# A change to a kernel

A Trainium2 kernel in Tile. Each change is traced through the code before it is run; then its result is given, and at the end why.

## The reference

~~~python
import math
import jax, jax.numpy as jnp
from jax import lax
import numpy as np
D_MODEL = 1024
BATCH = 1
SEQ = 1024
DEPTH = 2
N_A_LAYERS = max(1, DEPTH // 2)
N_B_LAYERS = DEPTH - N_A_LAYERS
A_HEADS = D_MODEL // 128
A_HEAD_DIM = 64
A_V_DIM = 2 * A_HEAD_DIM
A_QK_WIDTH = A_HEADS * 2 * A_HEAD_DIM
A_V_WIDTH = A_HEADS * A_V_DIM
LAMBDA_INIT_BASE = 0.8
LAMBDA_INIT_AMP = 0.6
LAMBDA_INIT_RATE = 0.3
ROPE_THETA = 500000.0
ROT_DIM = A_HEAD_DIM // 4
B_HEADS = D_MODEL // 64
B_HEAD_DIM = 64
B_WIDTH = B_HEADS * B_HEAD_DIM
D_FF = -(-8 * D_MODEL // (3 * 256)) * 256
Q_BLOCK = 128
EPS = 1e-6
kernel_name = 'yoco_diff_stickbreaking_trunk'
def rms_norm(x, g):
    x32 = x.astype(jnp.float32)
    y = x32 * lax.rsqrt(jnp.mean(x32 * x32, axis=-1, keepdims=True) + EPS)
    return (y * g.astype(jnp.float32)).astype(x.dtype)
def rope_tables(seq):
    pos = jnp.arange(seq, dtype=jnp.float32)
    inv_freq = ROPE_THETA ** (-jnp.arange(0, ROT_DIM, 2, dtype=jnp.float32) / ROT_DIM)
    ang = pos[:, None] * inv_freq[None, :]
    return jnp.cos(ang), jnp.sin(ang)
def apply_partial_rope(t, cos, sin):
    half = ROT_DIM // 2
    t1 = t[..., :half].astype(jnp.float32)
    t2 = t[..., half:ROT_DIM].astype(jnp.float32)
    r1 = t1 * cos - t2 * sin
    r2 = t2 * cos + t1 * sin
    return jnp.concatenate([r1.astype(t.dtype), r2.astype(t.dtype), t[..., ROT_DIM:]], axis=-1)
def to_blocks(t):
    b, h, s, d = t.shape
    return t.reshape(b, h, s // Q_BLOCK, Q_BLOCK, d).transpose(2, 0, 1, 3, 4)
def from_blocks(o):
    nb, b, h, qb, d = o.shape
    return o.transpose(1, 0, 3, 2, 4).reshape(b, nb * qb, h, d)
def diff_attention(h, w_qkv, w_o, lq1, lk1, lq2, lk2, subln_g, lambda_init, cos, sin):
    b, s, _ = h.shape
    qkv = h @ w_qkv
    q, k, v = jnp.split(qkv, [A_QK_WIDTH, 2 * A_QK_WIDTH], axis=-1)
    q = q.reshape(b, s, 2 * A_HEADS, A_HEAD_DIM).transpose(0, 2, 1, 3)
    k = k.reshape(b, s, 2 * A_HEADS, A_HEAD_DIM).transpose(0, 2, 1, 3)
    v = v.reshape(b, s, A_HEADS, A_V_DIM).transpose(0, 2, 1, 3)
    q = apply_partial_rope(q, cos, sin)
    k = apply_partial_rope(k, cos, sin)
    f32 = jnp.float32
    lam = (jnp.exp(jnp.sum(lq1.astype(f32) * lk1.astype(f32)))
           - jnp.exp(jnp.sum(lq2.astype(f32) * lk2.astype(f32))) + lambda_init)
    scale = A_HEAD_DIM ** -0.5
    kpos = jnp.arange(s)
    n_blocks = s // Q_BLOCK
    def block(args):
        qb, start = args
        sc = jnp.einsum('bhqd,bhkd->bhqk', qb, k).astype(f32) * scale
        qpos = start + jnp.arange(Q_BLOCK)
        mask = kpos[None, :] <= qpos[:, None]
        p = jax.nn.softmax(jnp.where(mask, sc, -jnp.inf), axis=-1)
        p = p.reshape(b, A_HEADS, 2, Q_BLOCK, s)
        a = p[:, :, 0] - lam * p[:, :, 1]
        return jnp.einsum('bhqk,bhkd->bhqd', a.astype(v.dtype), v)
    o = lax.map(block, (to_blocks(q), jnp.arange(n_blocks) * Q_BLOCK))
    o = from_blocks(o)
    o = rms_norm(o, subln_g) * (1.0 - lambda_init)
    return o.reshape(b, s, A_V_WIDTH).astype(h.dtype) @ w_o
def stick_breaking_attention(h, w_q, w_o, k, v):
    b, s, _ = h.shape
    q = (h @ w_q).reshape(b, s, B_HEADS, B_HEAD_DIM).transpose(0, 2, 1, 3)
    f32 = jnp.float32
    scale = B_HEAD_DIM ** -0.5
    kpos = jnp.arange(s)
    n_blocks = s // Q_BLOCK
    def block(args):
        qb, start = args
        z = jnp.einsum('bhqd,bhkd->bhqk', qb, k).astype(f32) * scale
        qpos = start + jnp.arange(Q_BLOCK)
        mask = kpos[None, :] < qpos[:, None]
        log_beta = jax.nn.log_sigmoid(z)
        log_1m = jnp.where(mask, jax.nn.log_sigmoid(-z), 0.0)
        between = lax.cumsum(log_1m, axis=3, reverse=True) - log_1m
        a = jnp.where(mask, jnp.exp(log_beta + between), 0.0)
        return jnp.einsum('bhqk,bhkd->bhqd', a.astype(v.dtype), v)
    o = lax.map(block, (to_blocks(q), jnp.arange(n_blocks) * Q_BLOCK))
    o = from_blocks(o).reshape(b, s, B_WIDTH)
    return o @ w_o
def swiglu(h, w_gate_up, w_down):
    gate, up = jnp.split(h @ w_gate_up, 2, axis=-1)
    return (jax.nn.silu(gate) * up) @ w_down
def setup_inputs(seed: int = 0) -> dict:
    key = jax.random.key(seed)
    ks = jax.random.split(key, 24)
    f32 = jnp.float32
    def w(k, shape, fan_in):
        return jax.random.normal(k, shape, f32) * (fan_in ** -0.5)
    def gain(k, shape):
        return 1.0 + 0.02 * jax.random.normal(k, shape, f32)
    return {
        'x': jax.random.normal(ks[0], (BATCH, SEQ, D_MODEL), f32),
        'a_w_qkv': w(ks[1], (N_A_LAYERS, D_MODEL, 2 * A_QK_WIDTH + A_V_WIDTH), D_MODEL),
        'a_w_o': w(ks[2], (N_A_LAYERS, A_V_WIDTH, D_MODEL), A_V_WIDTH),
        'a_lambda_q1': 0.1 * jax.random.normal(ks[3], (N_A_LAYERS, A_HEAD_DIM), f32),
        'a_lambda_k1': 0.1 * jax.random.normal(ks[4], (N_A_LAYERS, A_HEAD_DIM), f32),
        'a_lambda_q2': 0.1 * jax.random.normal(ks[5], (N_A_LAYERS, A_HEAD_DIM), f32),
        'a_lambda_k2': 0.1 * jax.random.normal(ks[6], (N_A_LAYERS, A_HEAD_DIM), f32),
        'a_subln_g': gain(ks[7], (N_A_LAYERS, A_V_DIM)),
        'kv_norm_g': gain(ks[8], (D_MODEL,)),
        'kv_w': w(ks[9], (D_MODEL, 2 * B_WIDTH), D_MODEL),
        'b_w_q': w(ks[10], (N_B_LAYERS, D_MODEL, B_WIDTH), D_MODEL),
        'b_w_o': w(ks[11], (N_B_LAYERS, B_WIDTH, D_MODEL), B_WIDTH),
        'mix_pre_g': gain(ks[12], (DEPTH, D_MODEL)),
        'mix_post_g': gain(ks[13], (DEPTH, D_MODEL)),
        'ffn_pre_g': gain(ks[14], (DEPTH, D_MODEL)),
        'ffn_post_g': gain(ks[15], (DEPTH, D_MODEL)),
        'ffn_w_gate_up': w(ks[16], (DEPTH, D_MODEL, 2 * D_FF), D_MODEL),
        'ffn_w_down': w(ks[17], (DEPTH, D_FF, D_MODEL), D_FF),
    }
def reference(x, a_w_qkv, a_w_o, a_lambda_q1, a_lambda_k1, a_lambda_q2, a_lambda_k2,
              a_subln_g, kv_norm_g, kv_w, b_w_q, b_w_o, mix_pre_g, mix_post_g,
              ffn_pre_g, ffn_post_g, ffn_w_gate_up, ffn_w_down):
    b, s, _ = x.shape
    cos, sin = rope_tables(s)
    shared_k = None
    shared_v = None
    for layer in range(DEPTH):
        h = rms_norm(x, mix_pre_g[layer])
        if layer < N_A_LAYERS:
            lambda_init = LAMBDA_INIT_BASE - LAMBDA_INIT_AMP * math.exp(-LAMBDA_INIT_RATE * layer)
            m = diff_attention(h, a_w_qkv[layer], a_w_o[layer],
                               a_lambda_q1[layer], a_lambda_k1[layer],
                               a_lambda_q2[layer], a_lambda_k2[layer],
                               a_subln_g[layer], lambda_init, cos, sin)
        else:
            if shared_k is None:
                kv = rms_norm(x, kv_norm_g) @ kv_w
                kk, vv = jnp.split(kv, 2, axis=-1)
                shared_k = kk.reshape(b, s, B_HEADS, B_HEAD_DIM).transpose(0, 2, 1, 3)
                shared_v = vv.reshape(b, s, B_HEADS, B_HEAD_DIM).transpose(0, 2, 1, 3)
            j = layer - N_A_LAYERS
            m = stick_breaking_attention(h, b_w_q[j], b_w_o[j], shared_k, shared_v)
        x = x + rms_norm(m, mix_post_g[layer])
        f = swiglu(rms_norm(x, ffn_pre_g[layer]), ffn_w_gate_up[layer], ffn_w_down[layer])
        x = x + rms_norm(f, ffn_post_g[layer])
    return x
_drawn_inputs = setup_inputs
def setup_inputs(seed=0):
    import zlib
    import numpy as np
    out = dict(_drawn_inputs(seed))
    spreads = {}
    factors = {'a_lambda_q2': 200.0, 'a_subln_g': 2.766, 'kv_norm_g': 98.169, 'ffn_post_g': 3.449}
    for name, (base, spread) in spreads.items():
        noise = np.random.default_rng([zlib.crc32(name.encode()), seed]).standard_normal(out[name].shape)
        drawn = base * np.exp(spread * noise) if base else spread * noise
        out[name] = __import__('jax').numpy.asarray(drawn.astype(out[name].dtype))
    for name, factor in factors.items():
        out[name] = (out[name] * factor).astype(out[name].dtype)
    return out
~~~

## The kernel

This version passes the check below. Parts that the changes do not touch are left out, as marked.

~~~python
import math
from collections import deque
from contextlib import ExitStack
import concourse.bass as bass
import concourse.tile as tile
from concourse import mybir
from concourse.masks import make_identity
from concourse._compat import with_exitstack
F32 = mybir.dt.float32
F32R = mybir.dt.float32r
BF16 = mybir.dt.bfloat16
AF = mybir.ActivationFunctionType
ALU = mybir.AluOpType
PSUM = bass.MemoryType.PSUM
DRAM = bass.MemoryType.DRAM
P = 128
T = 1024
D = 1024
NB = T // P
NC = D // P
EPS = 1e-6
A_HEADS = 8
B_PAIRS = 8
ROT = 16
NX = 7
D_FF = 2816
NF = D_FF // P
NEG = -1e30
LAMBDA_INIT = 0.8 - 0.6 * math.exp(-0.3 * 0)
PASSES = ((0, 0), (1, 0), (0, 1))
NE = 3
OPT_JOINT = [(7,), (0, 7), (0, 6, 7), (0, 1, 7), tuple(range(8)), (0, 5, 6, 7)]
OPT_GROUPS = [[2] * 9 + [4], [2] * 8 + [3, 3], [2] * 7 + [4, 4], [2] * 8 + [1, 2, 3], [1] + [2] * 9 + [3], [2] * 11]
OPT_WO = [[[3], [4], [5], [6, 7]], [[3], [4], [5], [6], [7]], [[3], [4], [5, 6], [7]], [[3, 4], [5], [6, 7]]]
OPT_PA0 = [[[0], [1], [2], [3]], [[0], [1], [2, 3]], [[0, 1], [2, 3]], [[0, 1], [2], [3]]]
PLAN = {
# ... lines 37 to 44 left out
def plan(k, d):
    return PLAN.get(k, d)
class Ev:
    def __init__(self, n=1):
        self.n, self.t, self.wait = n, 0.0, []
class Slots:
    def __init__(self, tiles=()):
        self.free = [(0.0, x) for x in tiles]
        self.wait = []
class Slot:
    def __init__(self, home, tile_):
        self.home, self.t = home, tile_
class Thread:
    def __init__(self, gen, prio, t, name):
        self.gen, self.prio, self.t, self.name = gen, prio, t, name
        self.seq, self.eng, self.r = 0, None, 0.0
class Weaver:
    LAT = dict(pe=0.2, act=0.17, dve=0.2, pool=0.16, sp=0.0)
    TICK, WARM = 10.24 / 3, 3060
    def __init__(self):
        self.clk = {e: 0.0 for e in self.LAT}
        self.pend = {e: [] for e in self.LAT}
        self.ready = deque()
        self.cur = None
        self.n = 0
        self.blocked = {}
        self.log = False
        self.tick, self.cols, self.warm = 0, 0, False
    def spawn(self, gen, prio, name=""):
        t = self.cur.t if self.cur else 0.0
        th = Thread(gen, prio, t, name)
        self.ready.append((th, None))
    def set(self, ev):
        ev.n -= 1
        ev.t = max(ev.t, self.cur.t)
        if ev.n == 0:
            for th in ev.wait:
                th.t, th.eng = max(th.t, ev.t), None
                self.blocked.pop(th, None)
                self.ready.append((th, None))
            ev.wait = []
    def put(self, *slots):
        for s in slots:
            home = s.home
            home.free.append((self.cur.t, s.t))
            self.serve(home)
    def give(self, home, tiles):
        for x in tiles:
            home.free.append((self.cur.t, x))
        while home.wait and home.free:
            if not self.serve(home):
                break
    def lend(self, src, dst, n, cut, book):
        for _ in range(n):
            s = yield ("acq", (src,))
            parts = cut(s.t)
            book.append((s, dst, parts))
            self.give(dst, parts)
    def unlend(self, book):
        for s, dst, parts in book:
            keep = [(t, x) for t, x in dst.free if not any(x is y for y in parts)]
            assert len(keep) == len(dst.free) - len(parts)
            dst.free = keep
            if s is not None:
                self.put(s)
# ... lines 110 to 122 left out
    def serve(self, home):
        home.wait = [w for w in home.wait if w[2][0]]
        if not home.wait or not home.free:
            return False
        k = min(range(len(home.wait)), key=lambda i: (home.wait[i][0].prio, home.wait[i][1]))
        th, _, live, homes = home.wait.pop(k)
        live[0] = False
        s = self.take(th, homes)
        self.blocked.pop(th, None)
        self.ready.append((th, s))
        return True
# ... lines 134 to 172 left out
    def pe_time(self, start, cost):
        cols, counted = cost
        k = int(start / self.TICK)
        if k != self.tick:
            self.warm = k == self.tick + 1 and self.cols >= self.WARM
            self.tick, self.cols = k, 0
        self.cols += counted
        return cols / (2372.0 if self.warm else 1200.0)
# ... lines 181 to 206 left out
def acq(*homes):
    return ("acq", homes)
def delay(t):
    return ("delay", t)
def PE(k, n=512):
    return ("pe", (k * n, k * n))
def PT(k):
    return ("pe", (k * 256, k * 128))
def ACT(n, extra=0):
    return ("act", (0.833 * n + 52 + 93 * extra) / 1e3)
def DVE(n, rate=1.04):
    return ("dve", (rate * n + 70) / 1e3)
def POOL(n, rate=0.86):
    return ("pool", (rate * n + 150) / 1e3)
def SP(x=0.62):
    return ("sp", x)
class InOrder:
    def __init__(self, tc, eng):
        self._tc, self._eng = tc, eng
    def __getattr__(self, name):
        f = getattr(self._eng, name)
        tc = self._tc
        def g(*a, **k):
            return tc.keep_in_program_order(f(*a, **k))
        return g
# ... lines 232 to 238 left out
):
    nc = tc.nc
    W = Weaver()
# ... lines 242 to 244 left out
    cpool = ctx.enter_context(tc.tile_pool(name="consts", bufs=1))
    psp = ctx.enter_context(tc.tile_pool(name="psum", bufs=1, space=PSUM))
    drp = ctx.enter_context(tc.tile_pool(name="scratch", bufs=1, space=DRAM))
    def tiles(pl, n, shape, dt, name):
        return [pl.tile(shape, dt, name=f"{name}{i}") for i in range(n)]
    ident = cpool.tile([P, P], F32, name="ident")
    make_identity(nc, ident)
    nhalf = cpool.tile([P, 4], F32, name="nhalf")
    pool.memset(nhalf, -0.5)
    small = Slots(tiles(cpool, 32, [P, 8], F32, "sm"))
    S_h = Slots(tiles(cpool, 8, [P, 4, 512], F32R, "hT"))
    S_w = Slots(tiles(cpool, 9, [P, 1024], F32R, "w"))
# ... lines 257 to 262 left out
    xd = [[drp.tile([P, D], F32, name=f"x{j}_{m}") for m in range(NB)] for j in range(3)]
    oA = drp.tile([D, T], F32, name="oA")
    oB = drp.tile([D, T], F32, name="oB")
    S_half, S_trx = Slots(), Slots()
    def halves(t):
        return [t[:, :512], t[:, 512:]]
    def whole(t):
        return [t]
    def f32(ap):
        return ap.bitcast(F32)
    class Ref:
        def __init__(self, slots, n):
            self.slots, self.n = slots, n
        def done(self):
            self.n -= 1
            if self.n == 0:
                W.put(*(self.slots() if callable(self.slots) else self.slots))
    jobs = []
    class Job:
        def __init__(self, srcs, gain=None, home=None, after=None, name=""):
            self.srcs, self.gain, self.home, self.after, self.name = srcs, gain, home, after, name
            self.ev, self.h, self.l = Ev(), None, None
            jobs.append(self)
# ... lines 286 to 349 left out
    def cview(t):
        return t.rearrange("p (c n) -> p c n", c=NC), 1024
    def col_job(src, gain=None, name=""):
        return Job([(src.rearrange("(c p) n -> p c n", p=P), cview)], gain=gain, name=name)
    def row_job(src, home=None, after=None, name=""):
        return Job([(src, lambda t: (t, 1024))], home=home, after=after, name=name)
    def rsq(ss, w, inv_n):
        yield DVE(w)
        dve.tensor_scalar(ss, ss, inv_n, EPS, op0=ALU.mult, op1=ALU.add)
        yield ("pool", 0.31 + 0.165 * w)
        pool.tensor_tensor(ss, ss, nhalf[:, :w], op=ALU.pow)
    class Hid:
        def __init__(self):
            self.tiles = [None, None]
            self.ev = [Ev() for _ in range(NB)]
            self.got = [Ev(), Ev()]
        def grab(self, th):
            s = []
            for _ in range(4):
                s.append((yield acq(S_h)))
            self.tiles[th] = s
            W.set(self.got[th])
        def ap(self, th, hl, c, lo=0, n=512):
            return self.tiles[th][hl * 2 + c // 4].t[:, c % 4, lo:lo + n]
        def put(self, th):
            W.put(*self.tiles[th])
    def to_hid(nm, v, hid, m, done):
        th, off = m // 4, (m % 4) * P
        yield hid.got[th]
        left = Ev(2)
        def evac(cg, bk):
            tpv = bk.t.rearrange("p (j t) -> p j t", j=4)
            dh = hid.tiles[th][cg].t[:, :, off:off + P]
            dl = hid.tiles[th][2 + cg].t[:, :, off:off + P]
            yield ACT(512)
            act.copy(dh, tpv)
            yield DVE(512)
            dve.tensor_tensor(dl, tpv, f32(dh), op=ALU.subtract)
            W.put(bk)
            W.set(left)
# ... lines 390 to 399 left out
    def transition(nm, m, parts, put_f, u, xsrc, gpost, gpre, xdst, hid, junk, done):
        xt = yield acq(S_trx, S_tr)
        yield SP(1.5)
        sp.dma_start(out=xt.t, in_=xsrc)
        ss = yield acq(small)
        own = yield acq(S_trx, S_tr)
        fg = own.t
# ... lines 407 to 409 left out
        def scale(j, f, f_ev):
            yield f_ev
            yield DVE(w)
            dve.tensor_tensor(fg[:, j * w:(j + 1) * w], f, gpost[:, j * w:(j + 1) * w], op=ALU.mult)
            W.set(scaled)
            W.set(read)
        def free():
            yield read
            put_f()
# ... lines 419 to 434 left out
        def store(cs):
            yield SP(1.5)
            sp.dma_start(out=xdst[:, cs], in_=xt.t[:, cs])
            yield delay(2.0)
            use.done()
# ... lines 440 to 463 left out
        W.put(ss)
        def fin():
            if own is not None:
                W.put(own)
            done()
        yield from to_hid(nm, u, hid, m, fin)
    hA, hFA, hB, hFB = Hid(), Hid(), Hid(), Hid()
    phase_done = {k: Ev() for k in ("A", "woA", "ffnA", "B", "woB", "ffnB")}
    proj_done = {k: Ev() for k in ("A", "B")}
    left_done = {k: Ev() for k in ("A", "B")}
    first_done = Ev()
    oA_ev = [[Ev(), Ev()] for _ in range(A_HEADS)]
    oB_ev = [[Ev() for _ in range(4)] for _ in range(B_PAIRS)]
    def phase_pool(name, side="left"):
        g = tc.tile_pool(name=name, bufs=1, side=side, reuse_waits="tile")
        return g, g.__enter__()
    def load_bcast(t, g, ev):
        yield SP(1.5)
        sp.dma_start(out=t, in_=g.partition_broadcast(P))
        yield delay(2.2)
        W.set(ev)
# ... lines 485 to 505 left out
    def bank_split(bk, dh, dl, n, scale=None, prio=None, lo=0):
        yield ACT(n, 0)
        if scale is None:
            act.copy(dh, bk)
            yield DVE(n)
            dve.tensor_tensor(dl, bk, f32(dh), op=ALU.subtract)
        else:
            act.activation(dh, bk, AF.Copy, scale=scale)
            yield DVE(n)
            dve.scalar_tensor_tensor(dl, bk, scale, f32(dh), op0=ALU.mult, op1=ALU.subtract)
    def stack(home, lo_src, hi_src, out_):
        for s in range(2):
            X = yield acq(home)
            own, oth = slice(s * 64, s * 64 + 64), slice((1 - s) * 64, (1 - s) * 64 + 64)
            for dst, src in ((X.t[own], lo_src), (X.t[oth], hi_src)):
                yield SP()
                sp.dma_start(out=f32(dst), in_=f32(src[own]))
            out_(s, X)
        yield delay(2.4)
    def score_mms(bk, X, Y, L, i, w):
        q0 = (i % 4) * P
        pe.matmul(bk[:, :w], X.t[:, q0:q0 + P], Y.t[:, :w], start=True, stop=False)
        pe.matmul(bk[:, :w], X.t[:, q0:q0 + P], L.t[:, :w], start=False, stop=True)
    def put_chunk(o, c, src, scale):
        oh, ol = o.t
        yield ACT(128, 1 if scale is not None else 0)
        if scale is None:
            act.copy(oh[:, c], src)
        else:
            act.activation(oh[:, c], src, AF.Copy, scale=scale)
        yield DVE(128)
        if scale is None:
            dve.tensor_tensor(ol[:, c], src, f32(oh[:, c]), op=ALU.subtract)
        else:
            dve.scalar_tensor_tensor(ol[:, c], src, scale, f32(oh[:, c]), op0=ALU.mult, op1=ALU.subtract)
    def pair_view(t):
        v = t.rearrange("p a b -> p (a b)").rearrange("p (h c n) -> p h c n", h=2, c=NC)
        return v[:, 0], v[:, 1]
    class Early:
        def __init__(self):
            self.sl = [None] * NB
            self.got = [Ev() for _ in range(NX)]
            self.ev7 = [Ev() for _ in range(NX)]
            self.put7 = [Ev() for _ in range(NX)]
            self.ev = [Ev() for _ in range(NB)]
            self.own = [None] * NB
# ... lines 552 to 577 left out
        yield st.l_ev
        for m in range(4, NX):
            e.sl[m] = s = yield acq(st.S_o)
            W.spawn(fill(m, s), plan("p.fill" + nm, 5), f"fill{m}")
    jobsA = []
    gA = cpool.tile([P, NC], F32, name="gA")
    gA_ev = Ev()
    rsA = cpool.tile([P, NB], F32, name="rsA")
    rs_ev = [Ev() for _ in range(NB)]
    def load_gA():
        with nc.allow_non_contiguous_dma(reason="gain columns"):
            yield SP()
            sp.dma_start(out=gA, in_=mix_pre_g[0].rearrange("(c p) -> p c", p=P))
        yield delay(2.0)
        W.set(gA_ev)
    def jobs_A():
        for h in range(A_HEADS):
            row = []
            for j in range(4):
                srcs = []
                for s in range(3):
                    src = a_w_qkv[0][j * 256:(j + 1) * 256, s * D + h * P:s * D + (h + 1) * P] \
                        .rearrange("(c p) n -> p c n", p=P)
                    def view(t, s=s):
                        return t[:, :768].rearrange("p (c n) -> p c n", c=2)[:, :, s * P:(s + 1) * P], 768
                    srcs.append((src, view))
                row.append(Job(srcs, gain=lambda j=j: (gA_ev, gA[:, 2 * j:2 * j + 2], 2), name=f"A{h}_{j}"))
            jobsA.append(row)
    def phase_A():
        gL, plL = phase_pool("phAl")
        S_xy = Slots(tiles(plL, 14, [P, 512], F32R, "xy"))
        S_st = Slots(tiles(plL, 4, [P, 512], F32R, "st"))
        g, pl = phase_pool("phA", "right")
        s_done = Ev()
        S_v = Slots(tiles(pl, 4, [P, 4, 256], F32R, "v"))
        S_at = Slots(tiles(pl, 4, [P, 512], F32R, "at"))
        S_rt = Slots(tiles(pl, 1, [P, 2, 4, ROT], F32, "rt"))
        S_ot = Slots(tiles(pl, 1, [P, P], F32, "ot"))
        own_half = tiles(pl, 5, [P, 512], F32, "fa")
        W.give(S_half, own_half)
        book = [(None, S_half, own_half)]
        def borrow():
            yield first_done
            yield from W.lend(S_tr, S_half, 5, halves, book)
        W.spawn(borrow(), 16, "borrow")
        mask = pl.tile([P, 512], F32, name="maskA")
        rc = pl.tile([P, NB, ROT], F32, name="rc")
        rs = pl.tile([P, NB, ROT], F32, name="rs")
        sc8 = pl.tile([P, 8], F32, name="sc8")
        lam_ev, rope_ev, mask_ev = Ev(), Ev(), Ev()
        nlam, gsub = sc8[:, 0:1], sc8[:, 1:2]
        def consts():
            yield POOL(512)
            pool.memset(mask, 0.0)
            yield POOL(128)
            pool.affine_select(mask[:, 384:], mask[:, 384:], pattern=[[-1, P]],
                               compare_op=ALU.is_ge, fill=NEG, base=0, channel_multiplier=1)
            W.set(mask_ev)
            yield SP()
            sp.dma_start(out=rc, in_=rope_c)
            yield SP()
            sp.dma_start(out=rs, in_=rope_s)
            W.set(rope_ev)
            yield SP()
            sp.dma_start(out=gsub, in_=subln_g[0].unsqueeze(1))
            lt = yield acq(S_half)
            lam4 = lt.t[:, :256].rearrange("p (j d) -> p j d", j=4)
            for j, t in enumerate((lq1, lk1, lq2, lk2)):
                yield SP()
                sp.dma_start(out=lam4[:, j, :], in_=t[0].partition_broadcast(P))
            yield delay(2.0)
            for j in range(2):
                yield DVE(64)
                dve.tensor_tensor_reduce(out=lt.t[:, 256:320], in0=lam4[:, 2 * j, :], in1=lam4[:, 2 * j + 1, :],
                                         scale=1.0, scalar=0.0, op0=ALU.mult, op1=ALU.add,
                                         accum_out=sc8[:, 2 + j:3 + j])
            yield ACT(2)
            act.activation(sc8[:, 2:4], sc8[:, 2:4], AF.Exp)
            yield DVE(2)
            dve.tensor_tensor(nlam, sc8[:, 3:4], sc8[:, 2:3], op=ALU.subtract)
            yield DVE(2)
            dve.tensor_scalar(nlam, nlam, -LAMBDA_INIT, None, op0=ALU.add)
            yield DVE(2)
            dve.tensor_scalar(gsub, gsub, 1.0 - LAMBDA_INIT, None, op0=ALU.mult)
            W.put(lt)
            W.set(lam_ev)
        W.spawn(consts(), 97, "constsA")
        class Head:
            def __init__(self):
                self.X = [[None, None], [None, None]]
                self.Y = [[None, None], [None, None]]
                self.L = [[None, None], [None, None]]
                self.v = [None, None]
                self.xy_ev = [Ev(), Ev()]
                self.v_ev = [Ev(4), Ev(4)]
                self.n, self.nv = [0, 0], 0
            def use(self, s, i):
                self.n[s] += 1
                if self.n[s] == 4:
                    W.put(self.X[s][0])
                if self.n[s] == 8:
                    W.put(self.X[s][1], *self.Y[s], *self.L[s])
                if sum(self.n) == 16 and self is heads[-1]:
                    W.set(s_done)
        heads = [Head() for _ in range(A_HEADS)]
        proj_gate = [Ev() for _ in range(A_HEADS)]
        def rope2(nt, th, hb, ev):
            rt = yield acq(S_rt)
            t1 = rt.t
            tb = slice(th * 4 + hb * 2, th * 4 + hb * 2 + 2)
            rcb = rc[:, tb].unsqueeze(2).broadcast_to([P, 2, 4, ROT])
            rsb = rs[:, tb].unsqueeze(2).broadcast_to([P, 2, 4, ROT])
            hr = ROT // 2
            rot = nt[:, :, :, :ROT]
            yield DVE(64)
            dve.tensor_tensor(t1[:, :, :, :hr], nt[:, :, :, hr:ROT], rsb[:, :, :, :hr], op=ALU.mult)
            yield DVE(64)
            dve.tensor_tensor(t1[:, :, :, hr:], nt[:, :, :, :hr], rsb[:, :, :, hr:], op=ALU.mult)
            yield DVE(128)
            dve.tensor_tensor(rot, rot, rcb, op=ALU.mult)
            yield DVE(128)
            dve.tensor_tensor(rot, rot, t1, op=ALU.add)
            W.put(rt)
            W.set(ev)
        def nview(s):
            return s.t.rearrange("p (b g d) -> p b g d", b=2, g=4)
        def rope(h, th, nats, nat_ev):
            hd = heads[h]
            yield rope_ev
            done = Ev(2)
            for hb in range(2):
                yield nat_ev[hb]
                W.spawn(rope2(nview(nats[hb]), th, hb, done), W.cur.prio + 20, "rope2")
            yield done
            st = []
            left = Ev(2)
            def evac(bk, dh, dl):
                yield from bank_split(bk.t, dh, dl, 512)
                W.put(bk)
                W.set(left)
            for qk in range(2):
                bk = yield acq(B_tp)
                yield PT(4)
                for b in range(4):
                    pe.transpose(bk.t[:, b * P:(b + 1) * P],
                                 nview(nats[b // 2])[:, b % 2, 2 * qk:2 * qk + 2, :]
                                 .rearrange("p g d -> p (g d)"), ident)
                sh = yield acq(S_st)
                sl = yield acq(S_st)
                st.append((sh, sl))
                W.spawn(evac(bk, sh.t, sl.t), W.cur.prio + 5.5, "evq")
            W.put(*nats)
            yield left
            (qh, ql), (kh, kl) = st
            def setx(s, X):
                hd.X[s][th] = X
            def sety(s, Y):
                hd.Y[s][th] = Y
            yield from stack(S_xy, qh.t, ql.t, setx)
            W.put(qh, ql)
            yield delay(-2.4)
            def setl(s, L):
                hd.L[s][th] = L
            yield from stack(S_xy, kh.t, kh.t, sety)
            W.put(kh)
            yield delay(-2.4)
            yield from stack(S_xy, kl.t, kl.t, setl)
            W.put(kl)
            W.set(hd.xy_ev[th])
        def proj():
            for h in range(A_HEADS):
                hd = heads[h]
                jb = jobsA[h]
                wref = None
                for th in range(2):
                    nats, nat_ev = [None, None], [Ev(2), Ev(2)]
                    nats[0] = yield acq(S_half)
                    nats[1] = yield acq(S_half)
                    hd.v[th] = yield acq(S_v)
                    W.spawn(rope(h, th, nats, nat_ev), -30, f"rope{h}{th}")
                    for bs in OPT_PA0[0 if th == 0 else 1]:
                        bks = []
                        for b in bs:
                            yield hA.ev[th * 4 + b]
                            bks.append((yield acq(B_mm)))
                        for j in range(4):
                            yield jb[j].ev
                            for bk, b in zip(bks, bs):
                                gran = 0
                                if not gran:
                                    yield PE(6, 384)
                                n = 6 * j
                                for cc in range(2):
                                    if gran:
                                        yield PE(3, 384)
                                    for (ah, wh) in PASSES:
                                        ww = (jb[j].h, jb[j].l)[wh].t[:, :768].rearrange("p (c n) -> p c n", c=2)
                                        pe.matmul(bk.t[:, :384], hA.ap(th, ah, 2 * j + cc, b * P, P), ww[:, cc],
                                                  start=(n == 0), stop=(n == 23))
                                        n += 1
                            if th == 1 and bs[-1] == 3:
                                W.put(jb[j].h, jb[j].l)
                        def evac(bk, nat, vv, b, m, nat_ev, v_ev):
                            yield rs_ev[m]
                            rs = rsA[:, m:m + 1]
                            yield ACT(256, 1)
                            act.activation(nat.t[:, (b % 2) * 256:(b % 2) * 256 + 256], bk.t[:, :256],
                                           AF.Copy, scale=rs)
                            W.set(nat_ev)
                            yield ACT(128, 1)
                            act.activation(vv[:, :P], bk.t[:, 256:384], AF.Copy, scale=rs)
                            yield DVE(186)
                            dve.scalar_tensor_tensor(vv[:, P:], bk.t[:, 256:384], rs, f32(vv[:, :P]),
                                                     op0=ALU.mult, op1=ALU.subtract)
                            W.put(bk)
                            W.set(v_ev)
                        for bk, b in zip(bks, bs):
                            W.spawn(evac(bk, nats[b // 2], hd.v[th].t[:, b], b, th * 4 + b, nat_ev[b // 2], hd.v_ev[th]),
                                    -12, "evp")
                    if h == A_HEADS - 1:
                        hA.put(th)
            W.set(proj_done["A"])
        all_o = Ev(2 * A_HEADS)
        S_fly = Slots(range(3))
        def sub_att(h, i, s, l2, res, ev):
            hd = heads[h]
            n = (i + 1) * P
            yield mask_ev
            mx = yield acq(small)
            k = (n + 511) // 512
            res[s] = []
            for ch in range(k):
                res[s].append((yield acq(S_half)))
            ws = [min(512, n - ch * 512) for ch in range(k)]
            for ch, w in enumerate(ws):
# ... lines 813 to 828 left out
            W.set(ev)
        def att(h, i, o4, ss4, o4_ev, fly, started):
            hd = heads[h]
            n = (i + 1) * P
            th = i // 4
            yield hd.xy_ev[0]
            if th:
                yield hd.xy_ev[1]
            l2 = yield acq(small)
            ev = Ev(2)
            res = [None, None]
# ... lines 840 to 850 left out
            yield DVE(58)
            dve.scalar_tensor_tensor(l2.t[:, 6:7], l2.t[:, 0:1], nlam, rl[:, 1:2], op0=ALU.mult, op1=ALU.mult)
            groups = list(range(th + 1))
            evs = [Ev() for _ in groups]
            ats = [None] * len(groups)
            def grp(g_):
                kk = min(4, i + 1 - 4 * g_)
                p0 = res[0][g_]
                bk = yield acq(B_tp)
                yield PT(kk)
                for j in range(kk):
                    pe.transpose(bk.t[:, j * P:(j + 1) * P], p0.t[:, j * P:(j + 1) * P], ident)
                W.put(p0)
                ah = yield acq(S_at)
                al = yield acq(S_at)
                ats[g_] = (ah, al)
                yield from bank_split(bk.t[:, :kk * P], ah.t[:, :kk * P], al.t[:, :kk * P], kk * P)
                W.put(bk)
                W.set(evs[g_])
            for g_ in groups:
                w = min(512, n - g_ * 512)
                p0, p1 = res[0][g_], res[1][g_]
                yield DVE(w + 58)
                dve.scalar_tensor_tensor(p0.t[:, :w], p1.t[:, :w], l2.t[:, 6:7], p0.t[:, :w],
                                         op0=ALU.mult, op1=ALU.add)
                W.put(p1)
                W.spawn(grp(g_), W.cur.prio - 3, "grp")
            for t in range(th + 1):
                yield hd.v_ev[t]
            pv = yield acq(B_pv)
            for g_ in groups:
                yield evs[g_]
                kk = min(4, i + 1 - 4 * g_)
                yield PE(2 * kk, 256)
                for j in range(kk):
                    for a in range(2):
                        pe.matmul(pv.t[:, :256], ats[g_][a].t[:, j * P:(j + 1) * P], hd.v[g_].t[:, j],
                                  start=(g_ + j == 0 and a == 0), stop=(4 * g_ + j == i and a == 1))
                W.put(*ats[g_])
            W.put(fly)
            ot = yield acq(S_ot)
            ib = i % 4
            ov = o4.t[:, ib * P:(ib + 1) * P]
            yield ACT(128, 1)
            act.activation(ot.t, pv.t[:, P:256], AF.Copy, scale=rl[:, 0:1])
            yield DVE(186)
            dve.scalar_tensor_tensor(ov, pv.t[:, :P], rl[:, 0:1], ot.t, op0=ALU.mult, op1=ALU.add)
            W.put(pv)
            yield ACT(128, 1)
            act.activation(ot.t, ov, AF.Square, accum_out=ss4.t[:, ib:ib + 1])
            W.put(ot, l2)
            hd.nv += 1
            if hd.nv == 8:
                W.put(*hd.v)
            W.set(o4_ev)
        def finish(h, th, o4, ss4, o4_ev):
            yield o4_ev
            yield from rsq(ss4.t[:, :4], 4, 1.0 / P)
            o4v = o4.t.rearrange("p (b d) -> p b d", b=4)
            r4 = ss4.t[:, :4].unsqueeze(2).broadcast_to([P, 4, P])
            if 0:
                yield DVE(512)
                dve.tensor_tensor(o4v, o4v, r4, op=ALU.mult)
            else:
                yield POOL(512, 1.7)
                pool.tensor_tensor(o4v, o4v, r4, op=ALU.mult)
            bk = yield acq(B_tp)
            yield PT(4)
            for ib in range(4):
                pe.transpose(bk.t[:, ib * P:(ib + 1) * P], o4.t[:, ib * P:(ib + 1) * P], ident)
            W.put(o4, ss4)
            if h == A_HEADS - 1:
                for ib in range(4):
                    m = th * 4 + ib
                    if m < NX:
                        yield eA.got[m]
                        yield from put_chunk(eA.sl[m], 7, bk.t[:, ib * P:(ib + 1) * P], gsub)
                        W.set(eA.put7[m])
                if th == 0:
                    W.put(bk)
                    W.set(all_o)
                    return
            oT = yield acq(S_half)
            yield ACT(512, 1)
            act.activation(oT.t, bk.t, AF.Copy, scale=gsub)
            W.put(bk)
            yield SP(0.8)
            sp.dma_start(out=oA[h * P:(h + 1) * P, th * 512:(th + 1) * 512], in_=oT.t)
            yield delay(2.0)
            W.put(oT)
            W.set(oA_ev[h][th])
            W.set(all_o)
        def att_main():
            for h in range(A_HEADS):
                hd = heads[h]
                for th in range(2):
                    o4 = yield acq(S_half)
                    ss4 = yield acq(small)
                    o4_ev = Ev(4)
                    for ib in [(0, 1, 2, 3), (3, 2, 1, 0), (1, 0, 3, 2)][0]:
                        i = th * 4 + ib
                        fly = yield acq(S_fly)
                        started = Ev()
                        W.spawn(att(h, i, o4, ss4, o4_ev, fly, started), 10, f"att{h}_{i}")
                        yield started
                    W.spawn(finish(h, th, o4, ss4, o4_ev), 30, f"fin{h}{th}")
        W.spawn(proj(), 29, "projA")
        W.spawn(att_main(), 21, "attA")
        yield s_done
        assert len(S_xy.free) == 14 and len(S_st.free) == 4
        gL.__exit__(None, None, None)
        W.set(left_done["A"])
        yield all_o
        W.unlend(book)
        g.__exit__(None, None, None)
        W.set(phase_done["A"])
    class WoState:
        pass
    def out_proj_jobs(wo, st):
        st.home, st.pool_ev, st.ehome, st.e_ev = Slots(), Ev(), Slots(), Ev()
        st.l_ev, st.S_o, st.early_left = Ev(), Slots(), Ev(5)
        row = [wo[c * P:(c + 1) * P] for c in range(NC)]
        st.jobs = [row_job(row[c], name=f"wo{c}") for c in range(4)]
        st.early = st.jobs + [row_job(row[c], home=st.ehome, after=st.e_ev, name=f"we{c}") for c in range(4, NC)]
        st.jobs = st.jobs + [row_job(row[c], home=st.home, after=st.pool_ev, name=f"wo{c}") for c in range(4, NC)]
    def wo_mms(bk, st_jobs, o, ch, c, first, last):
        for k, (ah, wh) in enumerate(PASSES):
            wt = (st_jobs[c].h, st_jobs[c].l)[wh].t
            pe.matmul(bk.t, o.t[ah][:, c], wt[:, ch * 512:(ch + 1) * 512],
                      start=(first and k == 0), stop=(last and k == 2))
    def wo_early(nm, st, early):
        yield proj_done[nm]
        own = []
        for _ in range(4):
            s = yield acq(S_h)
            own.append(s)
            v = s.t.rearrange("p a b -> p (a b)")
            W.give(st.ehome, [v[:, :1024], v[:, 1024:]])
        W.set(st.e_ev)
        st.part = [None] * NE
        st.f_ev = [Ev() for _ in range(NE)]
        def tail(m, bks, keep):
            if keep is not None:
                yield keep
            yield early.ev[m]
            if bks is None:
                bks = []
                for _ in range(2):
                    bks.append((yield acq(B_sc, B_mm, B_pv)))
            yield st.early[7].ev
            for ch in range(2):
                yield PE(3)
                wo_mms(bks[ch], st.early, early.sl[m], ch, 7, keep is not None, True)
            W.put(early.own[m])
            if keep is not None:
                raw = st.part[m]
                for ch in range(2):
                    cs = slice(ch * 512, ch * 512 + 512)
                    yield DVE(512)
                    dve.tensor_tensor(raw.t[:, cs], bks[ch].t, raw.t[:, cs], op=ALU.add)
                    W.put(bks[ch])
            else:
                st.part[m] = bks
            W.set(st.f_ev[m])
            W.set(st.early_left)
        for m in range(NE):
            yield early.ev7[m]
            bks = []
            for _ in range(2):
                bks.append((yield acq(B_mm)))
            for c in range(7):
                yield st.early[c].ev
                for ch in range(2):
                    yield PE(3)
                    wo_mms(bks[ch], st.early, early.sl[m], ch, c, c == 0, c == 6 and m < NE - 1)
            if m < NE - 1:
                kept = Ev()
                def keep(m=m, bks=bks, kept=kept):
                    raw = yield acq(S_raw)
                    for ch in range(2):
                        yield ACT(512)
                        act.copy(raw.t[:, ch * 512:(ch + 1) * 512], bks[ch].t)
                        W.put(bks[ch])
                    st.part[m] = raw
                    W.set(kept)
                W.spawn(keep(), plan("p.keep" + nm, 2), "keep")
                W.spawn(tail(m, None, kept), plan("p.tail" + nm, 4), f"tail{m}")
            else:
                W.spawn(tail(m, bks, None), plan("p.tail" + nm, 4), f"tail{m}")
        yield st.early_left
        W.put(*own)
    def phase_wo(nm, st, before, osrc, xsrc, xdst, g_post, g_pre, hid, early):
        yield left_done[before]
        gL, plL = phase_pool("wol" + nm)
        more = tiles(plL, 1, [P, 1024], F32, "trl")
        W.give(S_trx, more)
        W.give(st.S_o, [pair_view(t) for t in tiles(plL, 3, [P, 4, 512], F32R, "ow")])
        gpost = plL.tile([P, D], F32, name="gpost")
        gpre = plL.tile([P, D], F32, name="gpre")
        W.set(st.l_ev)
        gev = Ev(2)
# ... lines 1052 to 1057 left out
        junk = pl.tile([P, 1024], BF16, name="junk")
# ... lines 1059 to 1081 left out
        def tran(m, f_ev, parts, put):
            yield gev
            yield from transition("w" + nm, m, [(f, f_ev) for f in parts], put, None, xsrc[m], gpost, gpre, xdst[m], hid, junk,
                                  lambda: W.set(left))
        def tran_early(m):
            yield st.f_ev[m]
            pt = st.part[m]
            if isinstance(pt, list):
                yield from tran(m, st.f_ev[m], [b.t for b in pt], lambda: W.put(*pt))
            else:
                yield from tran(m, st.f_ev[m], [pt.t], lambda: W.put(pt))
# ... lines 1093 to 1130 left out
    def groups_of():
        gs, f = [], 0
        for n in OPT_GROUPS[0]:
            gs.append(list(range(f, f + n)))
            f += n
        return gs
    def ffn_jobs(layer, st):
        st.g, st.u, st.d = {}, {}, {}
        for gr in groups_of():
            for f in gr:
                st.g[f] = col_job(w_gate_up[layer][:, f * P:(f + 1) * P], name=f"g{f}")
                st.u[f] = col_job(w_gate_up[layer][:, D_FF + f * P:D_FF + (f + 1) * P], name=f"u{f}")
            for f in gr:
                st.d[f] = row_job(w_down[layer][f * P:(f + 1) * P], name=f"d{f}")
    def phase_ffn(nm, st, before, hin, xsrc, xdst, g_post, hout):
# ... lines 1146 to 1148 left out
        def opener():
# ... lines 1150 to 1153 left out
            stv["gpost"] = pl.tile([P, D], F32, name="gpostf")
            stv["junk"] = pl.tile([P, 1024], BF16, name="junkf")
# ... lines 1156 to 1191 left out
                        def silu(bk=bk, sv=sv, e=g_ev[th]):
                            yield ACT(512)
                            act.activation(sv, bk.t, AF.Silu)
                            W.put(bk)
                            W.set(e)
# ... lines 1197 to 1254 left out
                        def add(bk, av, e, gi=gi):
                            if gi == 0:
                                yield ACT(512)
                                act.copy(av, bk.t)
                            else:
                                yield DVE(512)
                                dve.tensor_tensor(av, bk.t, av, op=ALU.add)
                            W.put(bk)
                            W.set(e)
# ... lines 1264 to 1270 left out
    gB = cpool.tile([P, 2 * NC], F32, name="gB")
    gB_ev = Ev()
    def load_gB():
        with nc.allow_non_contiguous_dma(reason="gain columns"):
            yield SP()
            sp.dma_start(out=gB[:, :NC], in_=kv_norm_g.rearrange("(c p) -> p c", p=P))
            yield SP()
            sp.dma_start(out=gB[:, NC:], in_=mix_pre_g[1].rearrange("(c p) -> p c", p=P))
        yield delay(2.0)
        W.set(gB_ev)
    def jobs_B():
        for p in range(B_PAIRS):
            cs = slice(p * P, (p + 1) * P)
            cv = slice(D + p * P, D + (p + 1) * P)
            jobsB.append((col_job(b_w_q[0][:, cs], gain=lambda: (gB_ev, gB[:, NC:], NC), name=f"bq{p}"),
                          col_job(kv_w[:, cs], gain=lambda: (gB_ev, gB[:, :NC], NC), name=f"bk{p}"),
                          col_job(kv_w[:, cv], gain=lambda: (gB_ev, gB[:, :NC], NC), name=f"bv{p}")))
    def phase_B():
# ... lines 1289 to 1291 left out
        def opener():
# ... lines 1293 to 1302 left out
            mask = cst["mask"] = pl.tile([P, 512], F32, name="maskB")
# ... lines 1304 to 1311 left out
        def borrow():
            yield from W.lend(S_tr, S_half, 5, halves, book)
            yield from W.lend(S_raw, S_R, 1, halves, book)
        W.spawn(opener(), 12, "openB")
        class Pair:
            def __init__(self):
                self.X = [[None, None], [None, None]]
                self.Y = [[None, None], [None, None]]
                self.L = [[None, None], [None, None]]
                self.v = [[None, None], [None, None]]
                self.x_ev = [Ev(), Ev()]
                self.y_ev = [Ev(), Ev()]
                self.v_ev = [Ev(2), Ev(2)]
                self.n = [0, 0]
            def use(self, s):
                self.n[s] += 1
                if self.n[s] == 4:
                    W.put(self.X[s][0])
                if self.n[s] == 8:
                    W.put(self.X[s][1], *self.Y[s], *self.L[s])
                if sum(self.n) == 16 and self is pairs[-1]:
                    W.set(s_done)
        pairs = [Pair() for _ in range(B_PAIRS)]
        def qside(p, th, bk):
            pr = pairs[p]
            qh = yield acq(S_st)
            ql = yield acq(S_st)
            yield from bank_split(bk.t, qh.t, ql.t, 512, scale=0.125)
            W.put(bk)
            def setx(s, X):
                pr.X[s][th] = X
            yield from stack(S_xy, qh.t, ql.t, setx)
            W.put(qh, ql)
            W.set(pr.x_ev[th])
# ... lines 1346 to 1351 left out
            def sety(s, Y):
                pr.Y[s][th] = Y
            def setl(s, L):
                pr.L[s][th] = L
# ... lines 1356 to 1384 left out
        def proj():
            for p in range(B_PAIRS):
                order = [(w, th) for th in range(2) for w in ((0, 1, 2), (1, 2, 0), (2, 0, 1))[0]] if p == 0 else \
                    [[(w, th) for w in range(3) for th in range(2)], [(w, th) for w in (2, 0, 1) for th in range(2)],
                     [(w, th) for w in (1, 2, 0) for th in range(2)], [(w, th) for w in (0, 2, 1) for th in range(2)],
                     [(w, th) for th in range(2) for w in range(3)], [(w, th) for th in range(2) for w in (2, 0, 1)]
                     ][4]
                cnt = [2, 2, 2]
                for which, th in order:
                    jb = jobsB[p][which]
                    for m in range(4):
                        yield hB.ev[th * 4 + m]
                    yield jb.ev
                    bk = yield acq(*((B_mm, B_sc) if p == 0 else (B_mm,)))
                    gran = 0
                    for c in range(NC):
                        if not gran:
                            yield PE(3)
                        elif c % 2 == 0:
                            yield PE(6)
                        for k, (ah, wh) in enumerate(PASSES):
                            wt = (jb.h, jb.l)[wh].t.rearrange("p (c n) -> p c n", c=NC)
                            pe.matmul(bk.t, wt[:, c], hB.ap(th, ah, c),
                                      start=(c == 0 and k == 0), stop=(c == NC - 1 and k == 2))
                    cnt[which] -= 1
                    if cnt[which] == 0:
                        W.put(jb.h, jb.l)
                    side = (qside, kside, vside)[which]
                    W.spawn(side(p, th, bk), 14, f"side{which}_{p}{th}")
            hB.put(0)
            hB.put(1)
            W.set(proj_done["B"])
        S_fly = Slots(range(7))
        all_o = Ev(B_PAIRS * 4)
        def qblock(p, s, i, res, ev, started):
# ... lines 1420 to 1426 left out
            for ch in reversed(range(k)):
                be[ch] = yield acq(S_half)
            res[i % 2] = be
            W.set(started)
            carry = None
            if k > 1:
                carry = yield acq(small)
            for ch in reversed(range(k)):
                w = ws[ch]
                R = yield acq(S_R)
# ... lines 1437 to 1465 left out
            W.set(ev)
        def att(p, m, s, ob, ob_ev, fly, started):
            pr = pairs[p]
            for t in range(m // 2 + 1):
# ... lines 1470 to 1510 left out
            for jg in range(m + 1):
# ... lines 1512 to 1520 left out
                W.put(*ats[jg])
            W.put(fly)
            ol = yield acq(S_ol)
            yield ACT(256)
# ... lines 1525 to 1545 left out
        def att_main():
            yield mask_ev
            for p in range(B_PAIRS):
                pr = pairs[p]
                for m in range(4):
                    ob = yield acq(S_half)
                    ob_ev = Ev(2)
                    W.spawn(store(p, m, ob, ob_ev), -31, f"store{p}{m}")
                    for s in (range(2) if m % 2 == 0 or not 0 else (1, 0)):
                        fly = yield acq(S_fly)
                        started = Ev()
                        W.spawn(att(p, m, s, ob, ob_ev, fly, started), -30, f"attB{p}{m}{s}")
                        yield started
        W.spawn(proj(), 45, "projB")
# ... lines 1560 to 1578 left out
    def warm_up():
        z = yield acq(S_w)
        bk = yield acq(B_pv)
        yield DVE(256)
        dve.memset(f32(z.t[:, :256]), 0.0)
        for _ in range(19):
            yield PE(1, 256)
            pe.matmul(bk.t[:, :256], z.t[:, :P], z.t[:, :256], start=True, stop=True)
        W.put(z, bk)
# ... lines 1588 to 1607 left out
_INS = ['x', 'a_w_qkv', 'a_w_o', 'a_lambda_q1', 'a_lambda_k1', 'a_lambda_q2', 'a_lambda_k2',
        'a_subln_g', 'kv_norm_g', 'kv_w', 'b_w_q', 'b_w_o', 'mix_pre_g', 'mix_post_g',
        'ffn_pre_g', 'ffn_post_g', 'ffn_w_gate_up', 'ffn_w_down']
def rope_consts():
    import numpy as np
    f = np.float32
    pos = np.arange(T, dtype=f)
    inv = (f(500000.0) ** (-np.arange(0, ROT, 2, dtype=f) / f(ROT))).astype(f)
    ang = (pos[:, None] * inv[None, :]).astype(f)
    c, s = np.cos(ang).astype(f), np.sin(ang).astype(f)
    c = np.concatenate([c, c], axis=1).reshape(NB, P, ROT).transpose(1, 0, 2)
    s = np.concatenate([-s, s], axis=1).reshape(NB, P, ROT).transpose(1, 0, 2)
    return np.ascontiguousarray(c), np.ascontiguousarray(s)
def kernel(**inputs):
# ... lines 1622 to 1628 left out
    for name, a in data:
        arrays[f"in_{name}_dram"] = a
        args.append(nc.dram_tensor(f"in_{name}_dram", a.shape, mybir.dt.from_np(a.dtype),
                                   kind="ExternalInput").ap())
    args.append(nc.dram_tensor("out_0_dram", (1, T, D), F32, kind="ExternalOutput").ap())
# ... lines 1634 to 1638 left out
~~~

## The check

Each version is built for the chip and then run in the instruction-level simulator with its race detector on. The run must end, and the outputs must be finite and agree with the reference within bounds. A version can fail by a data race, a semaphore race, a deadlock, NaN or inf, wrong values, a read of memory that it has not written, or a refusal by the build. The simulator fills memory that was never written with NaN and refuses most reads of bytes that still belong to an earlier tile. Tile gives a tile its slot at its first write; tiles of one tag take their slots in the order in which the code first writes them, while other ready work may be reordered; a deadlock over slots is found when the kernel is built. The race detector takes semaphore waits and drains, with what follows from them, as order. Queue order serves between TensorE's matmuls and transposes, except in the row-tile case below; on another engine it does not order a compute instruction's write after an earlier compute instruction's read, whatever the distance. It also counts as data races, when nothing orders them, two engines on one PSUM bank and 32-partition quadrant, reads included; two matmuls from different row tiles of one tiling mode into one bank and quadrant; and two Pool instructions in which different Q7 cores both read or both write the same 16 partitions, the cores being counted from each operand's start partition. A wait on an engine's compute instruction covers its earlier compute instructions. Most reads of SBUF or PSUM bytes last written under another tensor's name are refused, padding included.

## Change 1, to the kernel above

~~~diff
--- before.py
+++ after.py
@@ -943,17 +943,18 @@
         def att_main():
             for h in range(A_HEADS):
                 hd = heads[h]
-                for th in range(2):
-                    o4 = yield acq(S_half)
-                    ss4 = yield acq(small)
-                    o4_ev = Ev(4)
-                    for ib in [(0, 1, 2, 3), (3, 2, 1, 0), (1, 0, 3, 2)][0]:
-                        i = th * 4 + ib
-                        fly = yield acq(S_fly)
-                        started = Ev()
-                        W.spawn(att(h, i, o4, ss4, o4_ev, fly, started), 10, f"att{h}_{i}")
-                        yield started
-                    W.spawn(finish(h, th, o4, ss4, o4_ev), 30, f"fin{h}{th}")
+                out4 = [None, None]
+                for i in ((0, 4, 1, 5, 2, 6, 3, 7) if h < A_HEADS - 1 else range(8)):
+                    th = i // 4
+                    if out4[th] is None:
+                        o4 = yield acq(S_half)
+                        ss4 = yield acq(small)
+                        out4[th] = (o4, ss4, Ev(4))
+                        W.spawn(finish(h, th, *out4[th]), 30, f"fin{h}{th}")
+                    fly = yield acq(S_fly)
+                    started = Ev()
+                    W.spawn(att(h, i, *out4[th], fly, started), 10, f"att{h}_{i}")
+                    yield started
         W.spawn(proj(), 29, "projA")
         W.spawn(att_main(), 21, "attA")
         yield s_done
~~~

### Trace

1. Hunks, in order; there is one, in `att_main` of `phase_A`.
 - `out4 = [None, None]`: a per-head pair of (o4, ss4, Ev(4)), one per half `th`. It touches `S_half`, `small` and an Ev.
 - The `i` order: heads 0 to 6 run `0, 4, 1, 5, 2, 6, 3, 7`, and head 7 runs `range(8)`. It touches the order in which `X`, `Y`, `L` and `v` of a head are read.
 - `finish` is spawned when the half is opened rather than after its four blocks.
 - `fly`, `started` and the `att` spawn stay, with `*out4[th]` as arguments. No pool, shape, PSUM tile or instruction is added.

2. Arguments. `att(h, i, o4, ss4, o4_ev, fly, started)` receives h, i, the three of `out4[th]`, fly and started, which matches. `finish(h, th, o4, ss4, o4_ev)` matches as well. `out4` is fresh for each head, and `(o4, ss4, Ev(4))` is bound into a tuple at once, so a later rebinding of `o4` does not reach the earlier half. Closed by `out4[th] = (o4, ss4, Ev(4))`.

3. Does the early `finish` run too soon? Its first line is `yield o4_ev`, an Ev(4), and each `att` ends in `W.set(o4_ev)`. Half 0 gets sets from i = 0, 1, 2, 3 and half 1 from i = 4, 5, 6, 7. The columns are `ib = i % 4`, so each half fills 0, 1, 2, 3 of its own o4 tile. All four columns of `ss4` are written before `rsq` reads `ss4.t[:, :4]`. Closed.

4. `S_half` occupancy. Heads 0 to 6 now hold two o4 halves together from their second block on. The pool has 5 own halves, and `W.lend(S_tr, S_half, 5, halves, book)` adds 10, for 15 in all. A waiting projection may hold four `nats` halves, and two o4 make six, so nine remain. A block of the second half needs k = 2 per `s`, which is 4. `att_main` yields `started` between spawns, but where `started` is set lies in a part of `att` left out. If it follows the acquisitions, blocks acquire in turn and nine suffice. Nothing printed closes a cycle. Before the loan, head 0 has 5 halves: o4 for half 0, then block 0. A later wait on `hd.xy_ev[1]` does not stop `rope`, which takes no halves and returns `nats`. No deadlock follows from the printed lines.

5. Value slots. `hd.nv == 8` puts both `hd.v` after all eight blocks, whatever their order. Closed by that count.

6. Query and key slots. The release is by count: `self.n[s] += 1`, then `if self.n[s] == 4: W.put(self.X[s][0])`, then at 8 the rest. `X[s][th]` is set by `setx` per half, and `score_mms` takes `q0 = (i % 4) * P` from a 512-column X, so one X tile serves the four blocks of one half. Is the fourth use still the last use of `X[s][0]`? Old order: uses 1 to 4 are i = 0, 1, 2, 3, and the put is right. New order for head 0:
 - use 1: i = 0, reads X[s][0]
 - use 2: i = 4, reads X[s][1]
 - use 3: i = 1, reads X[s][0]
 - use 4: i = 5, reads X[s][1], and X[s][0] is put here
 - use 5: i = 2 and use 7: i = 3 need X[s][0] after the put.
 The count is wrong for heads 0 to 6. The call of `use` sits in the left-out part of `sub_att`, but it can only run once per block and `s`, as 8 and 16 are its other marks.

7. Does somebody take the released slot before i = 2 and i = 3 issue their scores? `S_xy` has 14 tiles. One head takes X, Y and L for two `s` and two halves, which is 12, so two are spare once the previous head has let go. `rope(h + 1, 0)` asks for six in the order X, X, Y, Y, L, L. The two spare go to X. The next two are the ones released at use 4, so both become Y of the next head, by `stack(S_xy, kh.t, kh.t, sety)`. If that rope is already waiting, `put` calls `serve` and hands the slot over on the spot. If it arrives later, it still consumes all four free slots.

8. Is `rope(h + 1, 0)` that early? `proj` does not wait for attention of head h beyond `S_v` (4 slots: two heads), `nats` and the banks. Block i = 4 now needs `hd.xy_ev[1]`, so attention of head h passes its second block only after projection of head h is done, and projection of head h + 1 follows beside it. One half costs 4 blocks of 24 matmuls of 384 columns, 36864 columns, or about 16 us warm. Uses 1 to 4 cover 128 + 640 + 256 + 768 = 1792 of 4608 score columns, and use 7 comes after 384 + 896 more. The weaver's exact times cannot be formed, but seven heads and two `s` each give a window of three further blocks. At least one overlap is very likely.

9. What does an overlap do? The slot is the same Tile tile, not a new one, so the build sees a DMA write to it in program order and then a matmul reading it. Tile orders the DMA after the earlier reads, and the later matmul after the DMA. There is no race and no foreign tile name. Block i = 2 or 3 then multiplies key data of head h + 1 (`kh` on both halves) against its own Y and L in place of `qh`/`ql`. The scores are finite, softmax is bounded, and the rows for tokens 256 to 511 of that head are wrong.

10. Can the count break later? X[s][0] is put once, and use 8 puts X[s][1], Y and L once. `sum(self.n) == 16` on the last head sets `s_done`, and `len(S_xy.free) == 14` holds. Head 7 keeps 0 to 7, so its count is right. The assertion does not fire.

11. Could early release make a slot deadlock? Extra free slots only let ropes advance. Rope of head h, half 1 queues before rope of head h + 1 for `S_st` and `S_xy`, and attention of head h holds all its tiles by use 4. No cycle appears.

12. Weighing. The one fault is the count-based put of `X[s][0]` at the fourth use, which under the interleaved order leaves i = 2 and 3 reading a slot already handed to the next head's keys. It is certain that the slot is released early and very likely that it is rewritten first. Tile's tracking keeps it free of races, so the forecast is finite wrong values. A slot deadlock over `S_half` through unseen lines ranks far behind.

Verdict before the run: it gives wrong values (chance of passing: 6 in 100).

### Result

The version gave wrong values.

~~~text
output 0 (1, 1024, 1024): relative error 4.700e-01 (under 2e-2 is asked for); farthest at (0, 467, 307): 10.166413307189941 for -17.222780227661133
~~~

## Trying a fix

Steps 6 to 9 found this. Relative error 4.700e-01, farthest at (0, 467, 307), is the finite wrong value forecast there: token 467 lies in block i = 3. A repair must release `X[s][0]` after its own four blocks; `use` already receives `i`.

~~~diff
--- before.py
+++ after.py
@@ -672,8 +672,11 @@
                 self.v_ev = [Ev(4), Ev(4)]
                 self.n, self.nv = [0, 0], 0
+                self.low = [0, 0]
             def use(self, s, i):
                 self.n[s] += 1
-                if self.n[s] == 4:
-                    W.put(self.X[s][0])
+                if i < 4:
+                    self.low[s] += 1
+                    if self.low[s] == 4:
+                        W.put(self.X[s][0])
                 if self.n[s] == 8:
                     W.put(self.X[s][1], *self.Y[s], *self.L[s])
~~~

Blocks 0 to 3 alone now count toward the put of `X[s][0]`, in any order of use, and each tile still returns once, so 14 slots come back. The slot stays held longer, but head h already owns its 12 tiles by then and the next rope only waits. The left-out call likely passes the block number as `i`; if not, the put could fail. A cycle over `S_half` seems a smaller risk. Chance of passing: 90 in 100.

The patched version passed the check.

The run confirms that `hd.use` delivers an `i` that fits the test `i < 4`, which the try had guessed from a left-out call, and that no slot deadlock appeared; the patched version was not run on a chip. The patch cures the fault, adds no instruction or wait, and keeps the interleaved order. It gives up only the early, wrong return of `X[s][0]`.

## Why change 1 failed

A use count over a whole head that stops short of all its blocks marks the last use of one of its tiles only while the order of the blocks makes it so. The rule comes from `Head.use`, and the old ascending order of `att_main` protected it: blocks 0 to 3 were spawned before 4 to 7. Tile orders accesses to a tile but not its meaning, so a chip would compute the same wrong scores, since the emitted program itself overwrites the operand; not run there.

The trace in hindsight. Steps 6 and 9 decided it: the put at block 5, then a reused tile whose accesses Tile orders. Step 7 holds: 14 tiles less 12 leave two spare, and `put` calls `serve`, which gives a freed slot to a waiting thread; whether a rope already waits at that moment is not shown by the printed lines, and the step covers both cases. In step 8, "36864 columns, or about 16 us warm" and "1792 of 4608 score columns", for one `s`, both hold. Steps 4 and 6 rested on left-out lines of `att` and `sub_att`. The first result settles whether the slot is rewritten in time, and neither run deadlocked. The patched version keeps the two o4 halves of step 4. That step's nine remaining halves is too high as a floor: `att_main` waits only for `started` before it opens the next head, while the previous head's o4 halves stay held until `finish` puts them.

To carry over. When a change reorders the users of a buffer that is released by a use count, check that the count still marks that buffer's own last use; Tile orders accesses to a tile but does not know that a hand-made slot list gave it away early.
